# A change to a kernel

A Trainium2 kernel in raw Bass. Each change is traced through the code before it is run; then its result is given, and at the end why.

## The inputs

From the reference program:

~~~python
D_MODEL = 1024
BATCH = 1
SEQ = 256
DEPTH = 2
N_HEADS_MLA = 8
MLA_QK_NOPE = 64
MLA_QK_ROPE = 32
MLA_V = 64
MLA_Q_RANK = 768
MLA_KV_RANK = 256
MLA_QK = MLA_QK_NOPE + MLA_QK_ROPE
N_HEADS_SB = 8
SB_HEAD = 64
N_HEADS_MOBA = 8
MOBA_HEAD = 64
MOBA_BLOCK = 256
MOBA_TOPK = 3
MOBA_Q_CHUNK = 32
Q_BLOCK = 128
ROPE_THETA = 500000.0
PARTIAL_ROPE_DIM = MOBA_HEAD // 4
D_FF = 4 * D_MODEL
N_BRANCH = 3
EPS = 1e-6
NEG_INF = -1e30
W_MLA = N_HEADS_MLA * MLA_V
W_SB = N_HEADS_SB * SB_HEAD
W_MOBA = N_HEADS_MOBA * MOBA_HEAD
IN_SPLITS = (MLA_Q_RANK, MLA_KV_RANK, MLA_QK_ROPE, 3 * W_SB, 3 * W_MOBA, N_BRANCH * D_MODEL)
D_IN = sum(IN_SPLITS)
SPLIT_POINTS = [int(v) for v in np.cumsum(IN_SPLITS)[:-1]]
GRID_W = 64
CTX_LEN = 256
D_MIX = D_MODEL
W_F = D_MIX // 4
W_ATT = D_MIX // 4
W_CONV = D_MIX // 4
W_POOL = D_MIX // 4
HEAD_DIM = 64
N_HEADS = W_ATT // HEAD_DIM
N_KV_HEADS = N_HEADS // 2
GQA = N_HEADS // N_KV_HEADS
KV_DIM = N_KV_HEADS * HEAD_DIM
F_HEADS = 4
def setup_inputs(seed=0):
    out = dict(first_inputs(seed))
    for name, value in second_inputs(seed + 1).items():
        if name != "x":
            out[name + "_2"] = value
    return out
def setup_inputs(seed=0):
    import zlib
    import numpy as np
    out = dict(_drawn_inputs(seed))
    spreads = {}
    factors = {'norm1_g': 4.847,
     'q_norm_g': 8.0,
     'kv_norm_g': 8.0,
     'final_norm_g': 2.745,
     'ctx_2': 6.793,
     'b_mod_2': 2.819,
     'q_gain_2': 28.794,
     'k_gain_2': 29.594,
     'conv_b_2': 43.37,
     'pool_scale_2': 4.818}
    for name, (base, spread) in spreads.items():
        noise = np.random.default_rng([zlib.crc32(name.encode()), seed]).standard_normal(out[name].shape)
        drawn = base * np.exp(spread * noise) if base else spread * noise
        out[name] = __import__('jax').numpy.asarray(drawn.astype(out[name].dtype))
    for name, factor in factors.items():
        out[name] = (out[name] * factor).astype(out[name].dtype)
    return out
~~~

## The kernel

This version passes the check below. Parts that the changes do not touch are left out, as marked.

~~~python
from contextlib import ExitStack
import numpy as np
import concourse.bass as bass
from concourse import mybir
F32 = mybir.dt.float32
F32R = mybir.dt.float32r
BF16 = mybir.dt.bfloat16
I32 = mybir.dt.int32
ACT = mybir.ActivationFunctionType
ALU = mybir.AluOpType
AX_X = mybir.AxisListType.X
P = 128
D = 1024
KT = D // P
S = 256
TT = S // P
DEPTH = 2
HD = 64
# ... lines 19 to 22 left out
CW = 256
RAW = 5
SPLIT = 2
SLOT = KT * CW
# ... lines 27 to 31 left out
QK = 96
# ... lines 33 to 35 left out
MBQ, MBK, MBV, UQ, UKV = 11, 13, 15, 17, 21
GB, WSB, GC, WMB, GA, WMLA, WOUT, FF = 22, 26, 28, 32, 34, 38, 40, 44
FF_ORDER = [("up", 0), ("up", 1), ("down", 0), ("up", 2), ("down", 1), ("up", 3), ("down", 2), ("down", 3)]
FF_STEPS = [(kind, q, c) for kind, q in FF_ORDER for c in range(4)]
N_CHUNKS = FF + len(FF_STEPS)
PAIR_STEP = [6, 8, 10, 12, 17, 19, 21, 23, 25, 27, 29, 31]
PAIR_LAG = 2
SB, MB, MLA = range(3)
# ... lines 44 to 59 left out
def units_of(j):
    if is_down(j):
        return 0
    if j == UKV:
        return 6
    return 2 if is_out(j) else 1
RING = [sum(units_of(i) for i in range(j)) for j in range(N_CHUNKS + 1)]
DONE = [sum(max(1, units_of(i)) for i in range(j)) for j in range(N_CHUNKS + 1)]
# ... lines 68 to 98 left out
class Links:
    def __init__(self, engine, sem):
        self.engine, self.sem, self.n = engine, sem, 0
    def __call__(self, instruction):
        self.n += 1
        instruction.then_inc(self.sem, 1)
        self.engine.wait_ge(self.sem, self.n)
class Memory:
# ... lines 107 to 112 left out
    def sem(self, name):
        s = self.stack.enter_context(self.nc.semaphore(f"{self.tag}_{name}"))
        self.sems.append(s)
        return s
# ... lines 117 to 122 left out
def start_program(nc, a, keep):
    with ExitStack() as stack:
# ... lines 125 to 133 left out
        half = m.sb("half", [P, 2, S])
# ... lines 135 to 137 left out
        const_in, x_in, c_in, pos_in = (m.sem(n) for n in ("const_in", "x_in", "c_in", "pos_in"))
        pos_ready, pos_spread, turned, x_copied, c_turned = (
            m.sem(n) for n in ("pos_ready", "pos_spread", "turned", "x_copied", "c_turned"))
        c_expd, ang_ready, sin_ready, bf_ready, dve_link = (
            m.sem(n) for n in ("c_expd", "ang_ready", "sin_ready", "bf_ready", "dve_link"))
# ... lines 143 to 145 left out
        with nc.Block() as block:
            @block.sync
            def _(sp):
                sp.dma_start(k[:], a["consts1"]).then_inc(const_in, 16)
                sp.dma_start(x_tok[:], a["x"].rearrange("b (t p) d -> p (b t) d", p=P)).then_inc(x_in, 16)
                for v, src in enumerate((a["c"][0], a["c_2"][0], a["c_ctx_2"])):
                    sp.dma_start(c_rows[v * KT:(v + 1) * KT, :], src.rearrange("(k p) -> k p", p=P)).then_inc(c_in, 16)
                sp.dma_start(pos_i[:], a["positions"]).then_inc(pos_in, 16)
# ... lines 154 to 170 left out
            def _(act):
                act.wait_ge(const_in, 16)
                act.activation(keep.ident_bf[:], k[:, K_IDENT:K_IDENT + P], ACT.Copy).then_inc(bf_ready, 1)
                act.activation(keep.neg_bf[:], k[:, K_NEG:K_NEG + P], ACT.Copy).then_inc(bf_ready, 1)
                act.wait_ge(c_turned, 1)
                act.activation(c_exp[:], c_ps[:, 0:3 * KT], ACT.Exp, scale=-1.0).then_inc(c_expd, 1)
                for i in range(4):
                    act.wait_ge(turned, i + 1)
                    act.activation(keep.x[:, 2 * i:2 * i + 2, :], banks[i][:].rearrange("p (k t) -> p k t", k=2),
                                   ACT.Copy).then_inc(x_copied, 1)
                act.wait_ge(ang_ready, 1)
                act.activation(turn[:], ang[:], ACT.Sin).then_inc(sin_ready, 1)
                act.activation(half[:], ang[:], ACT.Sin, scale=0.5).then_inc(sin_ready, 1)
# ... lines 184 to 211 left out
def first_layers(nc, a, keep):
    with ExitStack() as stack:
        m = Memory(nc, stack, "first")
        raw = [m.sb(f"raw{i}", [P, SLOT]) for i in range(RAW)]
        w_hi = [m.sb(f"w_hi{i}", [P, SLOT], F32R) for i in range(SPLIT)]
        w_lo = [m.sb(f"w_lo{i}", [P, SLOT], F32R) for i in range(SPLIT)]
        h_hi = m.sb("h_hi", [P, KT, S], F32R)
        h_lo = m.sb("h_lo", [P, KT, S], F32R)
        parts = m.sb("parts", [P, 32, S], F32R)
        lat_hi, lat_lo = parts[:, 0:8, :], parts[:, 8:16, :]
        o_hi = {SB: parts[:, 16:20, :], MB: parts[:, 24:28, :], MLA: parts[:, 0:4, :]}
        o_lo = {SB: parts[:, 20:24, :], MB: parts[:, 28:32, :], MLA: parts[:, 4:8, :]}
        ff_hi = [parts[:, 0:8, :], parts[:, 16:24, :]]
        ff_lo = [parts[:, 8:16, :], parts[:, 24:32, :]]
# ... lines 226 to 241 left out
        mb_v = m.sb("mb_v", [P, TT, 512])
# ... lines 243 to 255 left out
        sums = m.sb("sums", [P, SUM_SLOTS, CW])
# ... lines 257 to 265 left out
        acc = [s_bank[0], s_bank[1], t_bank[0], o_bank]
        ssq = misc[:, 0:S]
        mod_ps = misc[:, S:S + 48]
        cols_ps = misc[:, S + 64:S + 64 + N_ROWS]
# ... lines 270 to 276 stand in the diff
        sq_ready, ssq_done, rstd_guess, ssq_used, full_ready, h_hi_made, h_ready = (
            m.sem(n) for n in ("sq_ready", "ssq_done", "rstd_guess", "ssq_used", "full_ready", "h_hi_made", "h_ready"))
        lat_scaled, lat_hi_made, lat_ready = (m.sem(n) for n in ("lat_scaled", "lat_hi_made", "lat_ready"))
        rope_swapped, rope_cos, rope_done, kpe_spread = (
            m.sem(n) for n in ("rope_swapped", "rope_cos", "rope_done", "kpe_spread"))
        scores_done, second_done, values_done = (m.sem(n) for n in ("scores_done", "second_done", "values_done"))
        z_ready, max_ready, exp_ready, prob_ready = (
            m.sem(n) for n in ("z_ready", "max_ready", "exp_ready", "prob_ready"))
        arg_ready, arg_exp, prob_t_ready, o_hi_made, o_ready = (
            m.sem(n) for n in ("arg_ready", "arg_exp", "prob_t_ready", "o_hi_made", "o_ready"))
        gate_ready, merge_added, merged_hi, merged_ready = (
            m.sem(n) for n in ("gate_ready", "merge_added", "merged_hi", "merged_ready"))
        relu_ready, relu_sqd, ff_hi_made, ff_ready = (
            m.sem(n) for n in ("relu_ready", "relu_sqd", "ff_hi_made", "ff_ready"))
        act_link, dve_link, pool_link = m.sem("act_link"), m.sem("dve_link"), m.sem("pool_link")
# ... lines 292 to 300 left out
        for j in range(N_CHUNKS):
            stream += [item for item in SUM_ORDER if SUM_STEP.get(item) == j - 2]
            stream.append(("chunk", j))
        place = {item: n for n, item in enumerate(stream)}
        def shape_of(j):
            if j == KPE:
                return KT, QK
            if UQ <= j < UKV:
                return Q_RANK // P, 2 * QK
            if j == UKV:
                return KV_RANK // P, 1024
            if is_out(j):
                return 4, 512
            return KT, CW
        def source_of(j):
            if j < QL:
                return "w_in", 0, C_SB + j * CW
            if j < KPE:
                return "w_in", 0, C_QL + (j - QL) * CW
            if j == KPE:
                return "w_in", 0, C_KPE - HD
            if j < UQ:
                return "w_in", 0, C_MB + (j - MBQ) * CW
            if j < UKV:
                return "w_uq", 0, (j - UQ) * 2 * QK
            if j == UKV:
                return "w_ukv", 0, 0
            for name, first, gates in (("w_o_sb", WSB, 1), ("w_o_moba", WMB, 2), ("w_o_mla", WMLA, 0)):
                if first - 4 <= j < first:
                    return "w_in", 0, C_GATE + gates * D + (j - first + 4) * CW
                if first <= j < first + 2:
                    return name, 0, (j - first) * 512
            if j < FF:
                return "w_out", 0, (j - WOUT) * CW
            kind, q, c = FF_STEPS[j - FF]
            return ("w_ff1", 0, q * D + c * CW) if kind == "up" else ("w_ff2", q * D, c * CW)
# ... lines 337 to 342 stand in the diff
        by_dve = [n % 3 != 1 if n < ADA_FIRST else v == 1 for n, (item, v) in enumerate(SUMS)]
        summed_no = [sum(by_dve[i] == by_dve[n] for i in range(n + 1)) for n in range(len(SUMS))]
        last_sum = {item: n for n, (item, v) in enumerate(SUMS)}
        def wait_summed(engine, n):
            engine.wait_ge(summed_dve if by_dve[n] else summed_pool, summed_no[n])
        def columns_before(j):
            return sum(item not in SUM_STEP or min(SUM_STEP[item] + SUM_LAG[v], N_CHUNKS - 1) <= j for item, v in SUMS)
        def sum_rows(engine, link, n):
# ... lines 351 to 354 left out
            w = raw[place[item] % RAW][:].rearrange("p (k c) -> p k c", k=KT)
# ... lines 356 to 364 left out
            else:
                if item[0] == "mod2":
                    wait_summed(engine, n - 1)
                link(engine.tensor_tensor(w, w, c.rearrange("p (k a) -> p k a", a=1).broadcast_to([P, KT, CW]),
                                          ALU.mult))
                for half in (4, 2):
# ... lines 371 to 375 left out
        def pair_stage(j):
            return [(n, s) for s in (2, 1, 0) for n, at in enumerate(PAIR_STEP) if at + s * PAIR_LAG == j]
        def qkv(branch):
            return {SB: (sb_q, sb_k, sb_v), MB: (mb_q, mb_k, mb_v), MLA: (mla_q, mla_k, mla_v)}[branch]
# ... lines 380 to 383 left out
        for j in range(UQ, UKV):
            ropes[j] = (mla_q[64:96, 2 * (j - UQ):2 * (j - UQ) + 2, :], 64, 96, "mla", SWAP_MLA)
        rope_no = {j: n for n, j in enumerate(sorted(ropes))}
# ... lines 387 to 390 left out
        with nc.Fori(0, DEPTH) as layer:
            with nc.Block() as block:
                @block.sync
                def _(sp):
                    one = bass.ds(layer, 1)
                    for name, at, n in (("b_ada", R_ADA, 48), ("norm1_g", R_N1, 8), ("norm2_g", R_N2, 8),
                                        ("q_norm_g", R_QN, 6), ("kv_norm_g", R_KVN, 2), ("b_mod_2", R_MOD2, N_MOD2)):
                        sp.dma_start(rows[at:at + n, :], a[name][one].rearrange("a (k p) -> (a k) p", p=P)).then_inc(
                            rows_in, 16)
                    for n, (kind, i) in enumerate(stream):
# ... lines 401 to 407 stand in the diff
                            src = a["w_ada" if kind == "ada" else "w_mod_2"][one, :, i * CW:(i + 1) * CW]
                            dst = raw[n % RAW][:].rearrange("p (k c) -> p k c", k=KT)
                        else:
                            name, r0, c0 = source_of(i)
                            nk, ncol = shape_of(i)
                            src = a[name][one, r0:r0 + nk * P, c0:c0 + ncol]
                            dst = view(raw[n % RAW], i)
# ... lines 415 to 428 stand in the diff
                        wait_summed(pe, n)
                        if kind == "ada":
                            pe.wait_ge(ssq_used, 1 + sum(j >= at for at in LAT_STEP))
# ... lines 432 to 458 left out
                    def scores(n):
                        branch, pair = n // 4, n % 4
                        q, kk, _ = qkv(branch)
                        if pair == 0:
# ... lines 463 to 466 left out
                            if branch == MLA:
                                for e in range(6):
                                    wait_evacuated(pe, RING[UKV] + e)
                                pe.wait_ge(rope_done, rope_no[UKV - 1] + 1)
                                pe.wait_ge(kpe_spread, 1)
                        for i in range(2):
# ... lines 473 to 482 left out
                            else:
                                pe.matmul(s[:, 0:P], qh[:, 0:P], kh[:, 0:P], start=True, stop=False,
                                          skip_group_check=True)
                                pe.matmul(s[:, 0:P], keep.ident_bf[:], keep.neg_bf[:], start=False, stop=True,
                                          skip_group_check=True)
                                pe.matmul(s[:, P:P + S], qh[:, P:S], kh, start=True, stop=False,
                                          skip_group_check=True)
# ... lines 490 to 492 left out
                    def second_products(n):
                        for i in range(2):
# ... lines 495 to 498 left out
                            if n // 4 == SB:
                                pe.matmul(t[:, 0:S], tri, prob[i][:, 0:S], start=True, stop=False,
                                          skip_group_check=True)
                                pe.matmul(t[:, P:S], ones, prob[i][:, S:S + P], start=False, stop=True,
                                          skip_group_check=True)
                                last = pe.matmul(t[:, S:S + P], tri, prob[i][:, S:S + P], start=True, stop=True,
                                                 skip_group_check=True)
# ... lines 506 to 509 left out
                    def values(n):
                        branch, pair = n // 4, n % 4
                        v = qkv(branch)[2]
                        if n:
                            pe.wait_ge(o_ready, n)
                        for i in range(2):
# ... lines 516 to 518 left out
                            pe.matmul(out[:, 0:S], v[:, 0, h * HD:(h + 1) * HD], prob_t[i][:, 0:S], start=True,
                                      stop=False, skip_group_check=True)
                            last = pe.matmul(out[:, P:S], v[:, 1, h * HD:(h + 1) * HD], prob_t[i][:, S:S + P],
                                             start=False, stop=True, skip_group_check=True)
                        last.then_inc(values_done, 1)
                    def bank_of(u):
# ... lines 525 to 580 stand in the diff
                            if j in (0, FF):
# ... lines 582 to 588 stand in the diff
                    for n in range(ADA_FIRST):
                        columns(n, 0)
                    for j in range(N_CHUNKS):
                        if j == FF:
# ... lines 593 to 598 left out
                            latent_squares(NORM_KV)
                        for n in range(columns_before(j - 1), columns_before(j)):
                            columns(n, j)
                        chunk(j)
# ... lines 603 to 615 stand in the diff
                                wait_evacuated(act, RING[WOUT + t // 2])
                            act.activation(sq[:, t:t + 2, :], keep.x[:, t:t + 2, :], ACT.Square).then_inc(sq_ready, 1)
                    def rstd_start(norm, dim):
                        act.wait_ge(ssq_done, norm + 1)
                        link(act.activation(rstd[:], ssq, ACT.Ln, bias=eps_col, scale=1.0 / dim))
                        act.activation(rstd[:], rstd[:], ACT.Exp, scale=-0.5).then_inc(rstd_guess, 1)
                    def h_high(n):
                        for t in range(KT):
                            act.wait_ge(full_ready, 8 * n + t + 1)
                            act.activation(h_hi[:, t, :], full[:, t, :], ACT.Copy).then_inc(h_hi_made, 1)
                    def latent_high(norm):
                        lo, hi = (0, 6) if norm == NORM_Q else (6, 8)
                        act.wait_ge(lat_scaled, norm - NORM_Q + 1)
                        for t in range(lo, hi):
                            act.activation(lat_hi[:, t, :], lat[:, t, :], ACT.Copy,
                                           scale=cols[:, R_QN + t:R_QN + t + 1]).then_inc(lat_hi_made, 1)
                    def after_scores(n):
                        if n // 4 == SB:
                            for i in range(2):
                                act.wait_ge(scores_done, 2 * n + i + 1)
                                act.activation(z_copy[i], s_bank[i][:, 0:384], ACT.Copy)
# ... lines 637 to 648 left out
                    def after_second(n):
                        for i in range(2):
# ... lines 651 to 653 left out
                            else:
                                act.wait_ge(second_done, 2 * n + i + 1)
                                act.activation(prob_t[i][:], t_bank[i][:, 0:384], ACT.Copy).then_inc(prob_t_ready, 1)
                    def after_values(n):
                        act.wait_ge(values_done, n + 1)
                        act.activation(o_hi[n // 4][:, n % 4, :], o_bank[:, 0:S], ACT.Copy).then_inc(o_hi_made, 1)
                    def evacuate(j):
                        if is_out(j) or WOUT <= j < FF or is_down(j):
                            return
                        for e in range(units_of(j)):
                            u = RING[j] + e
                            act.wait_ge(unit_done, DONE[j] + e + 1)
                            done, bank = evacuated[u % 2], dense[u % 2]
                            two = bank[:].rearrange("p (m t) -> p m t", m=2)
# ... lines 668 to 671 left out
                            elif j in (SBV, SBV + 1, MBV, MBV + 1):
                                v, c = (sb_v, j - SBV) if j < QL else (mb_v, j - MBV)
                                act.activation(v[:, :, c * CW:(c + 1) * CW], two, ACT.Copy).then_inc(done, 1)
                            elif j == KPE:
                                act.activation(kpe[64:96, :], bank[64:96, 0:S], ACT.Copy).then_inc(done, 1)
                            elif j < KPE:
                                t = 2 * (j - QL)
                                act.activation(lat[:, t:t + 2, :], two, ACT.Copy)
                                act.activation(sq[:, t:t + 2, :], two, ACT.Square).then_inc(done, 1)
                            elif j < MBV:
                                act.activation(ropes[j][0], two, ACT.Copy,
                                               scale=HEAD_SCALE if j < MBK else 1.0).then_inc(done, 1)
                            elif j < UKV:
                                act.activation(mla_q[0:QK, 2 * (j - UQ):2 * (j - UQ) + 2, :], two[0:QK], ACT.Copy,
                                               scale=MLA_SCALE).then_inc(done, 1)
                            elif j == UKV and e < 4:
                                act.activation(mla_k[0:HD, 2 * e:2 * e + 2, :], two[0:HD], ACT.Copy).then_inc(done, 1)
                            elif j == UKV:
                                act.activation(mla_v[:, e - 4, :], bank[:], ACT.Copy).then_inc(done, 1)
                            elif j < WOUT:
# ... lines 692 to 694 left out
                                act.activation(gate[:, t:t + 2, :], two, ACT.Exp, scale=-1.0).then_inc(done, 1)
                            else:
# ... lines 697 to 699 left out
                                act.activation(relu[n % 2], two, ACT.Relu).then_inc(done, 1)
                                wait_evacuated(act, u)
                                if c == 0 and q >= 2:
                                    act.wait_ge(unit_done, DONE[DOWN_END[q - 2]])
                                act.activation(ff_hi[q % 2][:, 2 * c:2 * c + 2, :], relu[n % 2],
                                               ACT.Square).then_inc(ff_hi_made, 1)
                    squares(NORM1)
# ... lines 707 to 714 stand in the diff
                            squares(NORM2)
                            rstd_start(NORM2, D)
                            h_high(1)
                        for n, stage in pair_stage(j):
                            (after_scores, after_second, after_values)[stage](n)
                        if j in LAT_STEP:
# ... lines 721 to 729 stand in the diff
                                act.wait_ge(merge_added, 4 + 2 * (j - WMLA) + e + 1)
                                act.activation(h_hi[:, t:t + 2, :], merged[:, t:t + 2, :], ACT.Copy).then_inc(
                                    merged_hi, 1)
                @block.gpsimd
                def _(pool):
# ... lines 735 to 738 left out
                    for j in range(N_CHUNKS):
# ... lines 740 to 762 left out
                            pool.tensor_tensor(relu_sq[n % 2], relu[n % 2], relu[n % 2], ALU.mult).then_inc(relu_sqd, 1)
                        for n, (item, _) in enumerate(SUMS):
                            if SUM_STEP.get(item) == j and not by_dve[n]:
                                sum_rows(pool, link, n)
# ... lines 767 to 778 stand in the diff
                        dve.wait_ge(columns_done, made)
                        dve.wait_ge(cols_ready, 1)
                        dve.tensor_tensor(mod[:, lo:hi], mod_ps[:, lo:hi], cols[:, R_ADA + lo:R_ADA + hi],
                                          ALU.add).then_inc(mod_read, 1)
# ... lines 783 to 816 left out
                    def h_low(n):
                        for t in range(KT):
                            dve.wait_ge(full_ready, 8 * n + t + 1)
                            dve.wait_ge(h_hi_made, 8 * n + t + 1)
                            dve.tensor_tensor(h_lo[:, t, :], full[:, t, :], h_hi[:, t, :].bitcast(F32),
                                              ALU.subtract).then_inc(h_ready, 1)
                    def latent_low(norm):
# ... lines 824 to 828 left out
                        for t in range(lo, hi):
                            dve.wait_ge(lat_hi_made, t + 1)
                            dve.scalar_tensor_tensor(out=lat_lo[:, t, :], in0=lat[:, t, :],
                                                     scalar=cols[:, R_QN + t:R_QN + t + 1],
                                                     in1=lat_hi[:, t, :].bitcast(F32), op0=ALU.mult,
                                                     op1=ALU.subtract).then_inc(lat_ready, 1)
# ... lines 835 to 876 left out
                    def after_values(n):
                        dve.wait_ge(o_hi_made, n + 1)
                        o = o_hi[n // 4][:, n % 4, :]
                        dve.tensor_tensor(o_lo[n // 4][:, n % 4, :], o_bank[:, 0:S], o.bitcast(F32),
                                          ALU.subtract).then_inc(o_ready, 1)
                    def evacuate(j):
# ... lines 883 to 890 left out
                        elif is_out(j):
                            first = {WSB: 0, WMB: 1, WMLA: 2}[j - j % 2]
                            dve.wait_ge(gate_ready, 4 * first + 4)
                            for e in range(2):
                                t, u = 4 * (j % 2) + 2 * e, RING[j] + e
                                dve.wait_ge(unit_done, DONE[j] + e + 1)
                                if first == 2:
                                    dve.wait_ge(merge_added, t // 2 + 1)
                                dst = gated if first else merged
# ... lines 900 to 902 left out
                        elif WOUT <= j < FF:
                            u = RING[j]
                            dve.wait_ge(unit_done, DONE[j] + 1)
                            residual(2 * (j - WOUT), dense[u % 2], 16).then_inc(evacuated[u % 2], 1)
                        elif j in UP_NO:
# ... lines 908 to 910 left out
                            dve.tensor_tensor(ff_lo[q % 2][:, 2 * c:2 * c + 2, :], relu_sq[n % 2],
                                              ff_hi[q % 2][:, 2 * c:2 * c + 2, :].bitcast(F32),
                                              ALU.subtract).then_inc(ff_ready, 1)
                        elif is_down(j) and FF_STEPS[j - FF][1] == 3:
                            c = FF_STEPS[j - FF][2]
                            dve.wait_ge(unit_done, DONE[j + 1])
                            residual(2 * c, acc[c], 40)
                    def residual(t, bank, gate_at):
                        for c in range(2):
                            last = dve.scalar_tensor_tensor(
                                out=keep.x[:, t + c, :], in0=bank[:, c * S:(c + 1) * S],
                                scalar=mod[:, gate_at + t + c:gate_at + t + c + 1], in1=keep.x[:, t + c, :],
                                op0=ALU.mult, op1=ALU.add)
# ... lines 924 to 932 stand in the diff
                            h_low(1)
                        for n, stage in pair_stage(j):
                            (after_scores, after_second, after_values)[stage](n)
                        if j in LAT_STEP:
                            latent_low(NORM_Q + LAT_STEP.index(j))
                        if j == WOUT:
# ... lines 939 to 947 stand in the diff
                        if WMLA <= j < WOUT:
                            for e in range(2):
                                t = 4 * (j - WMLA) + 2 * e
                                dve.wait_ge(merged_hi, 2 * (j - WMLA) + e + 1)
                                dve.tensor_tensor(h_lo[:, t:t + 2, :], merged[:, t:t + 2, :],
                                                  h_hi[:, t:t + 2, :].bitcast(F32), ALU.subtract).then_inc(
# ... lines 954 to 967 left out
def constants_second():
# ... lines 969 to 972 left out
    at = np.where((i[:, None] % HD) < 32, n[None, :] // GRID_W, n[None, :] % GRID_W).astype(np.float32)
# ... lines 974 to 981 left out
    for tt in range(TT):
# ... lines 983 to 985 left out
    for w, width in enumerate(POOL_WINDOWS):
# ... lines 987 to 990 left out
        for tt in range(TT):
            k[:, K2_POOL + (4 * tt + w) * S:K2_POOL + (4 * tt + w + 1) * S] = m[tt * P:(tt + 1) * P]
    return k
def second_start(nc, a, keep, keep2):
    with ExitStack() as stack:
# ... lines 996 to 1001 left out
        rows_in, ctx_in, const_in, turned, copied, cols_turned, cols_ready = (
            m.sem(n) for n in ("rows_in", "ctx_in", "const_in", "turned", "copied", "cols_turned", "cols_ready"))
        sq_ready, ssq_done, rstd_guess, act_link, dve_link = (
            m.sem(n) for n in ("sq_ready", "ssq_done", "rstd_guess", "act_link", "dve_link"))
# ... lines 1006 to 1008 left out
        with nc.Block() as block:
            @block.sync
            def _(sp):
                sp.dma_start(rows[:], a["final_norm_g"].rearrange("(k p) -> k p", p=P)).then_inc(rows_in, 16)
                sp.dma_start(ctx_tok[:], a["ctx_2"].rearrange("b (t p) d -> p (b t) d", p=P)).then_inc(ctx_in, 16)
                sp.dma_start(keep2.consts[:], a["consts2"]).then_inc(const_in, 16)
                sp.wait_ge(const_in, 16)
# ... lines 1016 to 1032 left out
            def _(act):
# ... lines 1034 to 1041 left out
                act.activation(cols[:], cols_ps[:, 0:KT], ACT.Copy).then_inc(cols_ready, 1)
                for i in range(4):
                    act.wait_ge(turned, i + 1)
                    act.activation(keep2.xc[:, 2 * i:2 * i + 2, :], banks[i][:].rearrange("p (k t) -> p k t", k=2),
                                   ACT.Copy).then_inc(copied, 1)
# ... lines 1047 to 1061 left out
def second_layer(nc, a, keep, keep2, l):
# ... lines 1063 to 1065 left out
    with ExitStack() as stack:
        m = Memory(nc, stack, f"second{l}")
        raw = [m.sb(f"raw{i}", [P, KT, W2]) for i in range(RAW2)]
        w_hi = [m.sb(f"w_hi{i}", [P, KT, W2], F32R) for i in range(SPLIT)]
        w_lo = [m.sb(f"w_lo{i}", [P, KT, W2], F32R) for i in range(SPLIT)]
        h_hi, h_lo = m.sb("h_hi", [P, KT, 2 * S], F32R), m.sb("h_lo", [P, KT, 2 * S], F32R)
        o_hi, o_lo = m.sb("o_hi", [P, KT, 2 * S], F32R), m.sb("o_lo", [P, KT, 2 * S], F32R)
# ... lines 1073 to 1104 left out
        rows_in, small_in = m.sem("rows_in"), m.sem("small_in")
        raw_in = [m.sem(f"raw_in{i}") for i in range(RAW2)]
        evacuated = [m.sem(f"evacuated{i}") for i in range(2)]
        hi_made, lo_made, unit_done, cols_turned, cols_ready, blank = (
            m.sem(n) for n in ("hi_made", "lo_made", "unit_done", "cols_turned", "cols_ready", "blank"))
        sq_ready, ssq_done, rstd_guess, ssq_used, full_ready, h_hi_made, h_ready = (
            m.sem(n) for n in ("sq_ready", "ssq_done", "rstd_guess", "ssq_used", "full_ready", "h_hi_made", "h_ready"))
        qk_scaled, qk_cos, qk_ready, k_moved = (m.sem(n) for n in ("qk_scaled", "qk_cos", "qk_ready", "k_moved"))
        qk_swapped = m.sem("qk_swapped")
        scores_done, second_done, values_done, max_ready, exp_ready, prob_ready, prob_t_ready, o_read = (
            m.sem(n) for n in ("scores_done", "second_done", "values_done", "max_ready", "exp_ready", "prob_ready",
                               "prob_t_ready", "o_read"))
        silu_exp, result_ready, o_hi_made, o_ready = (
            m.sem(n) for n in ("silu_exp", "result_ready", "o_hi_made", "o_ready"))
        act_link, dve_link = m.sem("act_link"), m.sem("dve_link")
# ... lines 1120 to 1142 left out
        def width(j):
# ... lines 1144 to 1154 left out
        def result_part(key):
# ... lines 1156 to 1161 left out
            name, first = {"pool_out": ("zp", 6), "fourier_out": ("zf", 0), "conv": ("zc", 4)}[kind]
            return silu[name][:, j, 0:T], slice(0, P), first + j, slice(0, T)
        with nc.Block() as block:
            @block.sync
            def _(sp):
                for src, at, n in ((a["norm_g_2"][l].rearrange("(k p) -> k p", p=P), R2_NORM, 8),
# ... lines 1168 to 1170 left out
                    sp.dma_start(rows[at:at + n, :], src).then_inc(rows_in, 16)
                for name, at in (("q_gain_2", R2_QG), ("k_gain_2", R2_KG)):
                    for i in range(2):
                        sp.dma_start(rows[at:at + 1, i * HD:(i + 1) * HD], a[name][l:l + 1, :]).then_inc(rows_in, 16)
                for c, i in enumerate(chunks):
                    if c >= RAW2:
                        sp.wait_ge(lo_made, c - RAW2 + 1)
# ... lines 1178 to 1181 left out
                    sp.dma_start(raw[c % RAW2][:], src.rearrange("(k p) c -> p k c", p=P)).then_inc(
                        raw_in[c % RAW2], 16)
                    if c == RAW2:
                        sp.dma_start(wf[:], a["w_fourier_2"][l].rearrange("(k p) c -> p k c", p=P)).then_inc(
                            small_in, 16)
                        sp.wait_ge(blank, 1)
# ... lines 1188 to 1192 left out
            def _(pe):
                def product(out, wh, wl, xh, xl, order):
                    for n, t in enumerate(order):
                        pe.matmul(out, wh(t), xh(t), start=n == 0, stop=False, skip_group_check=True)
                        pe.matmul(out, wh(t), xl(t), start=False, stop=False, skip_group_check=True)
                        last = pe.matmul(out, wl(t), xh(t), start=False, stop=n == len(order) - 1,
                                         skip_group_check=True)
                    return last
# ... lines 1201 to 1235 left out
                def values(n):
# ... lines 1237 to 1239 left out
                    nk = 4 - 2 * s
# ... lines 1241 to 1247 left out
                def unit(n):
# ... lines 1249 to 1252 left out
                    if kind == "w":
                        c = chunk_no[j]
                        pe.wait_ge(lo_made, c + 1)
                        wh, wl = w_hi[c % SPLIT], w_lo[c % SPLIT]
# ... lines 1257 to 1311 left out
                    last.then_inc(unit_done, 1)
# ... lines 1313 to 1324 left out
            def _(act):
                link = Links(act, act_link)
                def split(c):
                    landed(act, c)
                    if c >= SPLIT:
                        act.wait_ge(unit_done, done_at[chunks[c - SPLIT]])
                    act.activation(w_hi[c % SPLIT][:], raw[c % RAW2][:], ACT.Copy).then_inc(hi_made, 1)
# ... lines 1332 to 1341 left out
                def after_by_keys(n):
                    w = 2 * S - jobs[n][0] * S
                    for i in range(2):
                        act.wait_ge(second_done, 2 * n + i + 1)
                        act.activation(prob_t[i][:, 0:w], t_bank[i][:, 0:w], ACT.Copy).then_inc(prob_t_ready, 1)
                def high(key):
                    n = result_no[key]
                    part, r, tile, c = result_part(key)
                    act.wait_ge(result_ready, n + 1)
                    act.activation(o_hi[r, tile, c], part, ACT.Copy).then_inc(o_hi_made, 1)
                def evacuate(n):
# ... lines 1353 to 1357 left out
                    if name not in ("pool_out", "fourier_out"):
                        act.wait_ge(unit_done, n + 1)
# ... lines 1360 to 1363 left out
                    elif name == "v":
                        act.activation(v[:], bank[:].rearrange("p (t c) -> p t c", t=4), ACT.Copy).then_inc(done, 1)
# ... lines 1366 to 1368 left out
                    elif name == "up":
                        act.activation(up[:, 0:T // P, (j - 18) * P:(j - 17) * P],
                                       bank[:, 0:T].rearrange("p (t c) -> p t c", c=P), ACT.Copy).then_inc(done, 1)
                    elif name in ("uf", "cb", "cc"):
                        dst = {"uf": uf, "cb": cb, "cc": cc}[name]
                        act.activation(dst[:, j % 2, 0:T], bank[:, 0:T], ACT.Copy).then_inc(done, 1)
                    elif name == "pool_mean":
                        act.activation(dt[:, j, 0:T], bank[:, 0:T], ACT.Copy).then_inc(done, 1)
                    elif name == "fourier_head":
                        act.activation(ab[:, j, :, :], bank[:].rearrange("p (f c) -> p f c", f=2), ACT.Copy).then_inc(
# ... lines 1379 to 1429 left out
            def _(dve):
                link = Links(dve, dve_link)
                def split(c):
                    dve.wait_ge(hi_made, c + 1)
                    dve.tensor_tensor(w_lo[c % SPLIT][:], raw[c % RAW2][:],
                                      w_hi[c % SPLIT][:].bitcast(F32), ALU.subtract).then_inc(lo_made, 1)
# ... lines 1436 to 1486 left out
                def low(key):
                    n = result_no[key]
                    part, r, tile, c = result_part(key)
# ... lines 1490 to 1493 left out
                def after_values(n):
                    s, h = jobs[n]
                    part, r, _, _ = result_part(("att", n))
# ... lines 1497 to 1501 left out
                def evacuate(n):
# ... lines 1503 to 1531 left out
                    elif name in ("pool_out", "fourier_out"):
                        part = result_part((kind, j))[0]
# ... lines 1534 to 1544 left out
                def convolution(i):
# ... lines 1546 to 1553 left out
                    part = result_part(("conv", i))[0]
# ... lines 1555 to 1654 left out
~~~

## The check

Each version is built for the chip and then run in the instruction-level simulator with its race detector on. The run must end, and the outputs must be finite and agree with the reference within bounds. A version can fail by a data race, a semaphore race, a deadlock, NaN or inf, wrong values, a read of memory that it has not written, or a refusal by the build. The simulator fills memory that was never written with NaN and refuses most reads of bytes that still belong to an earlier tile.

## Change 1, to the kernel above

~~~diff
--- before.py
+++ after.py
@@ -270,7 +270,7 @@
         rows_in = m.sem("rows_in")
         raw_in = [m.sem(f"raw_in{i}") for i in range(RAW)]
         evacuated = [m.sem(f"evacuated{i}") for i in range(2)]
-        hi_made, lo_made, unit_done = (m.sem(n) for n in ("hi_made", "lo_made", "unit_done"))
+        hi_made, lo_made, half_used, unit_done = (m.sem(n) for n in ("hi_made", "lo_made", "half_used", "unit_done"))
         cols_turned, cols_ready, summed_pool, summed_dve, columns_done, mod_read, mod2_kept = (
             m.sem(n) for n in ("cols_turned", "cols_ready", "summed_pool", "summed_dve", "columns_done", "mod_read",
                                "mod2_kept"))
@@ -337,6 +337,16 @@
         def view(t, j):
             nk, nc_ = shape_of(j)
             return t[:, 0:nk * nc_].rearrange("p (k c) -> p k c", k=nk)
+        def half_columns(j, half):
+            nk, nc_ = shape_of(j)
+            n = nk // 2 * nc_
+            return slice(half * n, half * n + n)
+        def split_ahead(split, j, half):
+            if j + SPLIT < N_CHUNKS:
+                if j == UKV and half:
+                    split(j + SPLIT, 0)
+                if j != UKV or half:
+                    split(j + SPLIT, half)
         def landed(engine, item):
             n = place[item]
             engine.wait_ge(raw_in[n % RAW], 16 * (n // RAW + 1))
@@ -401,7 +411,7 @@
                         if n >= RAW:
                             old, o = stream[n - RAW]
                             if old == "chunk":
-                                sp.wait_ge(lo_made, o + 1)
+                                sp.wait_ge(lo_made, 2 * o + 2)
                             else:
                                 wait_summed(sp, last_sum[old, o])
                         if kind != "chunk":
@@ -415,14 +425,21 @@
                         sp.dma_start(dst, src.rearrange("a (k p) c -> p (a k) c", p=P)).then_inc(raw_in[n % RAW], 16)
                 @block.tensor
                 def _(pe):
-                    def product(out, wh, wl, xh, xl, nk, start=True, stop=True, first=None):
+                    def products(j, outs, nk, first=None, frees=True, start=True, stop=True):
                         for t in range(nk):
+                            if 2 * t in (0, nk):
+                                pe.wait_ge(lo_made, 2 * j + 1 + (t > 0))
                             if first is not None:
                                 pe.wait_ge(*first(t))
-                            pe.matmul(out, wh(t), xh(t), start=start and t == 0, stop=False, skip_group_check=True)
-                            pe.matmul(out, wh(t), xl(t), start=False, stop=False, skip_group_check=True)
-                            last = pe.matmul(out, wl(t), xh(t), start=False, stop=stop and t == nk - 1,
-                                             skip_group_check=True)
+                            for n, (out, still, moving) in enumerate(outs):
+                                pe.matmul(out, still[0](t), moving[0](t), start=start and t == n == 0, stop=False,
+                                          skip_group_check=True)
+                                pe.matmul(out, still[0](t), moving[1](t), start=False, stop=False,
+                                          skip_group_check=True)
+                                last = pe.matmul(out, still[1](t), moving[0](t), start=False,
+                                                 stop=stop and t == nk - 1, skip_group_check=True)
+                            if frees and 2 * t + 2 == nk:
+                                last.then_inc(half_used, 1)
                         return last
                     def columns(n, j):
                         (kind, g), v = SUMS[n]
@@ -525,56 +542,51 @@
                         if u >= 2:
                             wait_evacuated(pe, u - 2)
                         return dense[u % 2]
-                    def by_features(out, wh, wl, xh, xl, nk, width=P, first=None, start=(True, True), stop=True):
-                        for c in range(2):
-                            last = product(out[:, c, :], lambda t: wh[:, t, c * width:(c + 1) * width],
-                                           lambda t: wl[:, t, c * width:(c + 1) * width], lambda t: xh[:, t, :],
-                                           lambda t: xl[:, t, :], nk, first=first if c == 0 else None,
-                                           start=start[c], stop=stop)
-                        return last
+                    def cut(parts_, c):
+                        return [lambda t, part=part: part[:, t, c] for part in parts_]
                     def two(bank):
                         return bank[:].rearrange("p (m t) -> p m t", m=2)
+                    def by_features(j, out, w, x, nk, width=P, **options):
+                        outs = [(out[:, c, :], cut(w, slice(c * width, (c + 1) * width)), cut(x, slice(0, S)))
+                                for c in range(2)]
+                        return products(j, outs, nk, **options)
                     def chunk(j):
-                        pe.wait_ge(lo_made, j + 1)
-                        wh, wl = view(w_hi[j % SPLIT], j), view(w_lo[j % SPLIT], j)
+                        w = [view(part[j % SPLIT], j) for part in (w_hi, w_lo)]
+                        h = (h_hi, h_lo)
                         u = RING[j]
                         if j in (SBV, SBV + 1, MBV, MBV + 1):
                             out = two(bank_of(u))
-                            for tt in range(TT):
-                                last = product(out[:, tt, :], lambda t: h_hi[:, t, tt * P:(tt + 1) * P],
-                                               lambda t: h_lo[:, t, tt * P:(tt + 1) * P], lambda t: wh[:, t, :],
-                                               lambda t: wl[:, t, :], KT)
-                            last.then_inc(unit_done, 1)
+                            outs = [(out[:, tt, :], cut(h, slice(tt * P, (tt + 1) * P)), cut(w, slice(0, CW)))
+                                    for tt in range(TT)]
+                            products(j, outs, KT).then_inc(unit_done, 1)
                         elif j == KPE:
-                            last = product(bank_of(u)[0:QK, 0:S], lambda t: wh[:, t, :], lambda t: wl[:, t, :],
-                                           lambda t: h_hi[:, t, :], lambda t: h_lo[:, t, :], KT)
-                            last.then_inc(unit_done, 1)
+                            outs = [(bank_of(u)[0:QK, 0:S], cut(w, slice(0, QK)), cut(h, slice(0, S)))]
+                            products(j, outs, KT).then_inc(unit_done, 1)
                         elif UQ <= j < UKV:
                             pe.wait_ge(lat_ready, 6)
-                            by_features(two(bank_of(u))[0:QK], wh, wl, lat_hi, lat_lo, 6, QK).then_inc(unit_done, 1)
+                            by_features(j, two(bank_of(u))[0:QK], w, (lat_hi, lat_lo), 6, QK).then_inc(unit_done, 1)
                         elif j == UKV:
                             pe.wait_ge(lat_ready, 8)
-                            kv_hi, kv_lo = lat_hi[:, 6:8, :], lat_lo[:, 6:8, :]
+                            kv = (lat_hi[:, 6:8, :], lat_lo[:, 6:8, :])
                             for e in range(4):
-                                by_features(two(bank_of(u + e)), wh[:, :, CW * e:CW * e + CW],
-                                            wl[:, :, CW * e:CW * e + CW], kv_hi, kv_lo, 2).then_inc(unit_done, 1)
-                            vh, vl = (w.rearrange("p k (h c) -> p k h c", h=8)[:, :, :, HD:P] for w in (wh, wl))
+                                by_features(j, two(bank_of(u + e)), [part[:, :, CW * e:CW * e + CW] for part in w], kv, 2,
+                                            frees=False).then_inc(unit_done, 1)
+                            values_w = [lambda t, part=part: part.rearrange("p k (h c) -> p k h c", h=8)[:, t, :, HD:P]
+                                        for part in w]
                             for tt in range(TT):
                                 out = bank_of(u + 4 + tt)[:].rearrange("p (h c) -> p h c", h=8)
-                                product(out, lambda t: kv_hi[:, t, tt * P:(tt + 1) * P],
-                                        lambda t: kv_lo[:, t, tt * P:(tt + 1) * P], lambda t: vh[:, t, :, :],
-                                        lambda t: vl[:, t, :, :], 2).then_inc(unit_done, 1)
+                                products(j, [(out, cut(kv, slice(tt * P, (tt + 1) * P)), values_w)], 2,
+                                         frees=tt == TT - 1).then_inc(unit_done, 1)
                         elif is_out(j):
                             branch = {WSB: SB, WMB: MB, WMLA: MLA}[j - j % 2]
                             pe.wait_ge(o_ready, 4 * branch + 4)
                             for e in range(2):
-                                by_features(two(bank_of(u + e)), wh[:, :, CW * e:CW * e + CW],
-                                            wl[:, :, CW * e:CW * e + CW], o_hi[branch], o_lo[branch],
-                                            4).then_inc(unit_done, 1)
+                                by_features(j, two(bank_of(u + e)), [part[:, :, CW * e:CW * e + CW] for part in w],
+                                            (o_hi[branch], o_lo[branch]), 4, frees=e == 1).then_inc(unit_done, 1)
                         elif is_down(j):
                             _, q, c = FF_STEPS[j - FF]
                             pe.wait_ge(ff_ready, 4 * q + 4)
-                            by_features(two(acc[c]), wh, wl, ff_hi[q % 2], ff_lo[q % 2], KT, start=(q == 0, False),
+                            by_features(j, two(acc[c]), w, (ff_hi[q % 2], ff_lo[q % 2]), KT, start=q == 0,
                                         stop=q == 3).then_inc(unit_done, 1)
                         else:
                             first = None
@@ -582,7 +594,7 @@
                                 first = lambda t: (h_ready, 8 * (j == FF) + t + 1)
                             if j == WOUT:
                                 first = lambda t: (merged_ready, t // 2 + 1)
-                            by_features(two(bank_of(u)), wh, wl, h_hi, h_lo, KT, first=first).then_inc(unit_done, 1)
+                            by_features(j, two(bank_of(u)), w, h, KT, first=first).then_inc(unit_done, 1)
                     pe.wait_ge(rows_in, 96)
                     pe.transpose(cols_ps, rows[:], k[0:N_ROWS, K_IDENT:K_IDENT + N_ROWS]).then_inc(cols_turned, 1)
                     sum_squares(NORM1)
@@ -603,13 +615,13 @@
                 @block.scalar
                 def _(act):
                     link = Links(act, act_link)
-                    def split(j):
+                    def split(j, half):
                         landed(act, ("chunk", j))
                         if j >= SPLIT:
-                            act.wait_ge(unit_done, DONE[j - SPLIT + 1])
-                        nk, ncol = shape_of(j)
-                        act.activation(w_hi[j % SPLIT][:, 0:nk * ncol], raw[place["chunk", j] % RAW][:, 0:nk * ncol],
-                                       ACT.Copy).then_inc(hi_made, 1)
+                            act.wait_ge(*((unit_done, DONE[j - SPLIT + 1]) if half else (half_used, j - SPLIT + 1)))
+                        c = half_columns(j, half)
+                        act.activation(w_hi[j % SPLIT][:, c], raw[place["chunk", j] % RAW][:, c], ACT.Copy).then_inc(
+                            hi_made, 1)
                     def squares(norm):
                         for t in range(0, KT, 2):
                             if norm == NORM2:
@@ -707,8 +719,9 @@
                     act.wait_ge(cols_turned, 1)
                     act.activation(cols[:], cols_ps, ACT.Copy).then_inc(cols_ready, 1)
                     rstd_start(NORM1, D)
-                    split(0)
-                    split(1)
+                    for j in range(SPLIT):
+                        for half in range(2):
+                            split(j, half)
                     h_high(0)
                     for j in range(N_CHUNKS):
                         if j == FF:
@@ -721,9 +734,9 @@
                             norm = NORM_Q + LAT_STEP.index(j)
                             rstd_start(norm, (Q_RANK, KV_RANK)[norm - NORM_Q])
                             latent_high(norm)
+                        split_ahead(split, j, 0)
                         evacuate(j)
-                        if j + SPLIT < N_CHUNKS:
-                            split(j + SPLIT)
+                        split_ahead(split, j, 1)
                         if WMLA <= j < WOUT:
                             for e in range(2):
                                 t = 4 * (j - WMLA) + 2 * e
@@ -767,12 +780,11 @@
                 @block.vector
                 def _(dve):
                     link = Links(dve, dve_link)
-                    def split(j):
-                        dve.wait_ge(hi_made, j + 1)
-                        nk, ncol = shape_of(j)
-                        dve.tensor_tensor(w_lo[j % SPLIT][:, 0:nk * ncol], raw[place["chunk", j] % RAW][:, 0:nk * ncol],
-                                          w_hi[j % SPLIT][:, 0:nk * ncol].bitcast(F32), ALU.subtract).then_inc(
-                                              lo_made, 1)
+                    def split(j, half):
+                        dve.wait_ge(hi_made, 2 * j + half + 1)
+                        c = half_columns(j, half)
+                        dve.tensor_tensor(w_lo[j % SPLIT][:, c], raw[place["chunk", j] % RAW][:, c],
+                                          w_hi[j % SPLIT][:, c].bitcast(F32), ALU.subtract).then_inc(lo_made, 1)
                     def modulation(n):
                         lo, hi, made = ((0, 16, columns_before(0)), (16, 24, columns_before(WOUT)),
                                         (24, 40, columns_before(WOUT)), (40, 48, columns_before(WOUT)))[n]
@@ -924,9 +936,11 @@
                         return last
                     dve.tensor_copy(keep.mod2[:, 0], keep.mod2[:, 1]).then_inc(mod2_kept, 1)
                     norm_x(0, NORM1)
-                    split(0)
+                    split(0, 0)
+                    split(0, 1)
                     h_low(0)
-                    split(1)
+                    split(1, 0)
+                    split(1, 1)
                     for j in range(N_CHUNKS):
                         if j == FF:
                             norm_x(1, NORM2)
@@ -939,9 +953,9 @@
                             modulation(1)
                         if j == N_CHUNKS - 4:
                             modulation(3)
+                        split_ahead(split, j, 0)
                         evacuate(j)
-                        if j + SPLIT < N_CHUNKS:
-                            split(j + SPLIT)
+                        split_ahead(split, j, 1)
                         for n, (item, _) in enumerate(SUMS):
                             if SUM_STEP.get(item) == j and by_dve[n]:
                                 sum_rows(dve, link, n)
~~~

### Trace

1. Diff in order.
 - Adds semaphore `half_used`.
 - Adds `half_columns` (a slice of `w_hi`, `w_lo` and `raw`) and `split_ahead`.
 - The sync queue waits for `2 * o + 2` of `lo_made`.
 - `product` becomes `products`: the t loop is outside, outputs inside; it waits on `lo_made` twice and increments `half_used` mid-way.
 - `by_features` and every branch of `chunk` are rewritten over banks `dense` and `acc`.
 - The ACT `split` takes a half, waiting on `half_used` for half 0 and on `unit_done` for half 1.
 - The prologues split 0 and 1 by halves, and each loop puts half 0 before `evacuate` and half 1 after it.
 - The DVE `split` does the same on `w_lo`.

2. `half_used` comes from `m.sem`, which appends it to `m.sems` like its neighbours. Only PE increments it, so each threshold has one meaning within a layer.

3. Is `lo_made` counted rightly? DVE increments it in the order (0,0), (0,1), (1,0), (1,1), and so on. Chunk j's halves give 2j+1 and 2j+2. For j=75 the last value is 152. The sync wait `2 * o + 2` covers both halves of the old raw slot. DVE's subtraction waits for ACT's copy through `hi_made`, so both readers of raw are finished. The raw ring closes.

4. Do the PE waits fall on the right t? `2 * t in (0, nk)` gives t=0 and t=4 for nk=8, t=0 and 3 for nk=6, t=0 and 2 for nk=4, and t=0 and 1 for nk=2. `half_columns` ends half 0 at nk//2 rows, so each t reads a half already waited for. Read-after-write on w closes.

5. Does interleaving two groups in one bank break accumulation? `start and t == n == 0` is true only for output 0 at t=0. The Trainium skill's PSUM page says that such a flag clears bits over the bank's written quadrants, and that a later unflagged matmul overwrites where the bit is clear. Output 1 at t=0 lands on disjoint columns and overwrites; later t add. UQ writes partitions 0 to 95 for both outputs, so the quadrants match. For down chunks, `start=q == 0` starts bank `acc[c]` once, and q=1..3 add. The values come out right.

6. Is `half_used` incremented once per chunk? `2 * t + 2 == nk` fires at t=3, 2, 1, 0 for nk=8, 6, 4, 2. UKV frees only at `tt == TT - 1`, and the out chunks only at `e == 1`. By then earlier units have read their rows. The count after chunk j is j+1, with no instruction carrying both increments, since nk is at least 2.

7. Could half 0 before `evacuate` deadlock? In UKV, units e=2 onward need evacuations of that same chunk, and `half_used` comes with the last unit. `split_ahead` does nothing at half=0 there and runs both halves afterwards, on ACT and DVE alike. For out chunks, unit u+1 needs evacuation of u-1, from an earlier chunk. WOUT needs `merged_ready`, produced in iterations 38 and 39. Down chunks need `ff_ready` from earlier up chunks. No cycle shows in the printed lines.

8. Does `half_used` of chunk j-2 protect everything that half 0 of chunk j overwrites? The buffer is the same, `j % SPLIT`. Extents in columns:
 - An ordinary chunk has nk=8, 256 columns: halves 0:1024 and 1024:2048.
 - UKV (2 x 1024) and out chunks (4 x 512): the same boundary at 1024.
 - KPE (8 x 96): halves 0:384 and 384:768.
 - UQ chunks (6 x 192): halves 0:576 and 576:1152.
 The boundary is therefore not the same for all chunks.

9. Take KPE. Chunks QL to KPE-1 fill eight `lat` tiles, two each, and MBQ=11 follows, so KPE is 10. Chunk 12 is ordinary (`j < UQ`), and both use slot 0. At j=10 ACT runs `split(12, 0)`: it waits for `landed` and `half_used` >= 11, then writes `w_hi[0][:, 0:1024]`. PE's increment to 11 is on chunk 10's t=3 matmul. Its matmuls for t=4..7 still read columns 384:768 of `w_hi[0]` and `w_lo[0]`. The write covers exactly these. DVE's `split(12, 0)` then writes `w_lo[0]` 0:1024, also overlapping.

10. Does another wait order them? Before this change ACT waited for `unit_done` at `DONE[j - SPLIT + 1]`, the end of chunk 10; half 0 no longer does. `landed` depends on a DMA into raw, whose slot is freed by `lo_made` or the sums, neither of which follows chunk 10's matmuls. `evacuate(10)`, which waits for `unit_done`, now comes after half 0. ACT's pair stages at j=10 wait for PE products; the tail of PE's loop ends at `chunk(j)`, so any pair products precede chunk 10. PE's t=4 wait, `lo_made` >= 22, was met before. Nothing orders t=4..7 with the write.

11. The same overlap recurs. Chunk 19 to UKV (21): the write 0:1024 meets reads of 576:1152. Chunk 20 to 22 likewise. Between 17 and 19 the shapes agree, and from 15 to 17 the new half 0 is smaller, 0:576 inside 0:1024; those close. Half 1 always waits for `unit_done`, so it closes too.

12. Weighing: accumulation, counts and deadlock close. The unordered write in step 9 is present in the first layer on every schedule, because the required edge does not exist, and the race detector should meet it at chunk 12's first half. Wrong weights for KPE could follow only as a consequence. The forecast is a data race in SBUF between ACT's write of `w_hi` and PE's reads.

Verdict before the run: it fails with a data race (chance of passing: 4 in 100).

### Result

The version failed with a data race.

~~~text
RaceCondition: Single-core race (core 0)
WRITE(first_w_hi0) without proper synchronization with prior op READ(first_w_hi0) which is PE instruction #573, but this WRITE is only synchronized with PE instructions through #571.
Prior Instruction I-1507 :  PE Matmult out=[dt.float32@first_dense0_set:[[512, 96], [1, 256]]] in=[dt.float32r@first_h_lo_set+1024:[[2048, 128], [1, 256]], dt.float32r@first_w_hi0_set+384:[[2048, 128], [1, 96]]] start_tensor_calc=False stop_tensor_calc=False tile_size=(128, 128) tile_position=(0, 0) 
Current Instruction I-5462 : ACT Activation wait:S[first_half_used]>=11 out=[dt.float32r@first_w_hi0_set:[[2048, 128], [1, 1024]]] in=[dt.float32@first_raw4_set:[[2048, 128], [1, 1024]], 0, 1, 0] func=ActivationFunctionType.Copy  update:S[first_hi_made]++1
~~~

## Trying a fix

Steps 8 to 11 found it. WRITE I-5462 is ACT's `split(12, 0)`, columns 0:1024, released by `first_half_used` >= 11 through PE #571. READ #573 is chunk 10's t=4, at `first_w_hi0` +384. `half_used` suffices only where the new half ends no later.

~~~diff
--- before.py
+++ after.py
@@ -619,5 +619,6 @@
                         landed(act, ("chunk", j))
                         if j >= SPLIT:
-                            act.wait_ge(*((unit_done, DONE[j - SPLIT + 1]) if half else (half_used, j - SPLIT + 1)))
+                            whole = half or half_columns(j, 0).stop > half_columns(j - SPLIT, 0).stop
+                            act.wait_ge(*((unit_done, DONE[j - SPLIT + 1]) if whole else (half_used, j - SPLIT + 1)))
                         c = half_columns(j, half)
                         act.activation(w_hi[j % SPLIT][:, c], raw[place["chunk", j] % RAW][:, c], ACT.Copy).then_inc(
~~~

First halves of chunks 12, 21 and 22 now wait for all of chunks 10, 19 and 20; the rest keep `half_used`. DVE's writes of `w_lo` follow through `hi_made`. The new waits precede `evacuate`, but those chunks have one unit, whose bank needs only older evacuations, so no cycle appears. What remains is an order in left-out lines that rested on the old waits; that risk looks small. Chance of passing: 87 in 100.

The patched version passed the check.

The run confirms that the race is gone and that no deadlock or wrong value took its place; the patched version was not run on a chip. The patch cures the fault: each of the three first halves overwrites columns that the old chunk reads at its last t, so no release before that t would be enough. In chunks 19 and 20 the three matmuls of the second output at t=5 read 1056:1152, outside the write, and are waited for all the same. It gives up the early start for chunks 12, 21 and 22 alone. The remaining risk was a guess at left-out lines.

## Why change 1 failed

A partial release by itself protects an overwrite only if its increment follows the last read of every byte overwritten; the code's column extents decide this. Before the change, the `unit_done` wait covered the whole old chunk, whatever the shapes. The Trainium skill's architecture overview calls unsynced concurrent access to the same memory a real hazard.

On a chip, chunk 12's weights could be multiplied into KPE (not run).

The trace in hindsight. The forecast was right, by the real cause: steps 8 to 10 are the deciding steps, and they hold, save for the word "exactly" in step 9: the write covers 0:1024, of which 384:768 is a part. The result settles the question in step 10 about another ordering wait, which leaned partly on left-out lines of the PE loop and the sums: none reached past the t=3 matmul. The further overlaps of step 11 (19 to 21, 20 to 22) were not reported by the failing run, which stopped at the first race; in the patched version 1024 > 576 selects `unit_done` for both. That stop also left the deadlock questions of step 7 and the accumulation of step 5 untested; the patched version ran to the end with right values, which bears both out for that version.

To carry over. When a whole-buffer release is split into partial releases, compare the columns that the new owner writes with the columns that the old owner has released, for each pair of successive owners of the same slot.
